# A change to a kernel

A Trainium2 kernel in Tile. Each change is traced through the code before it is run; then its result is given, and at the end why.

## The inputs

From the reference program:

~~~python
D_MODEL = 2048
BATCH = 1
SEQ = 256
DEPTH = 1
S5_WIDTH = D_MODEL // 2
S5_GROUP = 16
S5_GROUPS = S5_WIDTH // S5_GROUP
S5_STATE = 64
S5_DT_MIN = 0.001
S5_DT_MAX = 0.1
DN_HEADS = 8
DN_DK = 128
DN_DV = 128
DN_QK_WIDTH = DN_HEADS * DN_DK
DN_V_WIDTH = DN_HEADS * DN_DV
DN_CONV = 4
DN_CHUNK = 64
DN_DT_MIN = 0.001
DN_DT_MAX = 0.1
FFN_DIM = 5632
FFN_CONV = 3
NORM_EPS = 1e-6
OFF_U = S5_WIDTH
OFF_QKV = OFF_U + 2 * DN_QK_WIDTH + DN_V_WIDTH
OFF_Z = OFF_QKV + DN_V_WIDTH
OFF_BETA = OFF_Z + DN_HEADS
OFF_ALPHA = OFF_BETA + DN_HEADS
OFF_GS = OFF_ALPHA + D_MODEL
N_IN = OFF_GS + D_MODEL
SPLITS = [OFF_U, OFF_QKV, OFF_Z, OFF_BETA, OFF_ALPHA, OFF_GS]
HEAD_DIM_A = 64
HQ_A = 16
HKV_A = 4
GQA_GROUP = HQ_A // HKV_A
WINDOW = 128
ROPE_THETA = 10000.0
H_B = 4
DK_B = D_MODEL // 2 // H_B
DV_B = D_MODEL // H_B
GK_RANK = 16
GK_NORMALIZER = 16.0
CHUNK = 64
D_FF = ((8 * D_MODEL // 3 + 255) // 256) * 256
CONV_WIDTH = 3
EPS = 1e-6
Q_A = HQ_A * HEAD_DIM_A
QK_B = H_B * DK_B
def setup_inputs(seed=0):
    out = dict(first_inputs(seed))
    for name, value in second_inputs(seed + 1).items():
        if name != "x":
            out[name + "_2"] = value
    return out
def setup_inputs(seed=0):
    import zlib
    import numpy as np
    out = dict(_drawn_inputs(seed))
    spreads = {}
    factors = {'mix_norm_w': 3.919,
     's5_log_dt': 35.352,
     's5_a_re': 64.0,
     's5_a_im': 35.064,
     's5_b_re': 48.536,
     's5_b_im': 50.488,
     's5_c_re': 49.088,
     's5_c_im': 49.408,
     'dn_norm_w': 7.907,
     'ffn_norm_w': 3.538,
     'mix_norm_pre_2': 5.133,
     'mix_norm_post_2': 8.0,
     'attn_sinks_2': 64.0,
     'b_gk_2': 4.35,
     'gla_norm_2': 8.0,
     'ffn_norm_pre_2': 21.259,
     'ffn_norm_post_2': 34.486,
     'conv_b_2': 21.312}
    for name, (base, spread) in spreads.items():
        noise = np.random.default_rng([zlib.crc32(name.encode()), seed]).standard_normal(out[name].shape)
        drawn = base * np.exp(spread * noise) if base else spread * noise
        out[name] = jnp.asarray(drawn.astype(out[name].dtype))
    for name, factor in factors.items():
        out[name] = (out[name] * factor).astype(out[name].dtype)
    return out
~~~

## The kernel

This version passes the check below. Parts that the changes do not touch are left out, as marked.

~~~python
import numpy as np
import concourse.bass as bass
import concourse.tile as tile
from concourse import mybir
F32 = mybir.dt.float32
F32R = mybir.dt.float32r
I32 = mybir.dt.int32
A = mybir.AluOpType
AF = mybir.ActivationFunctionType
PSUM = bass.MemoryType.PSUM
DRAM = bass.MemoryType.DRAM
P = 128
L = 256
DM = 2048
KT = DM // P
EPS = 1e-6
NEG = -1.0e30
MAGIC = 12582912.0
PI2 = float(np.float32(6.2831849))
HALF_FF = 22
class Job:
    def __init__(self, name, kt, groups, form="F", k0=0):
        self.name, self.kt, self.groups, self.form, self.k0 = name, kt, groups, form, k0
def _pair(base, n):
    return [[base + 2 * i, base + 2 * i + 1] for i in range(n // 2)]
WIDE = [[4 * i + n for n in range(4)] for i in range(3)] + [[12, 13], [14, 15]]
# ... lines 27 to 58 left out
SOURCE = {
# ... lines 60 to 72 left out
JOB_SRC = {j: s for s, js in SOURCE.items() for j in js}
def chunk_list(job):
    out = []
    for gi, g in enumerate(job.groups):
        step = 16 // len(g)
        for k in range(0, job.kt, step):
            out.append((gi, k, min(step, job.kt - k)))
    return out
def pack_offsets():
    off, sizes = {}, {}
    for j in job_list():
        src = JOB_SRC[j.name]
        at = sizes.get(src, 0)
        for gi, k, nk in chunk_list(j):
            off[j.name, gi, k] = at
            at += P * nk * P * len(j.groups[gi])
        sizes[src] = at
    return off, sizes
QA_HEADS = [0, 4, 1, 5, 2, 6, 3, 7, 8, 12, 9, 13, 10, 14, 11, 15]
def tile_columns(src, w):
    if src == "w_in":
        pad = np.zeros((w.shape[0], P), w.dtype)
        pad[:, 0:8] = w[:, 5120:5128]
        pad[:, 32:40] = w[:, 5128:5136]
        return [w[:, :1024], pad, w[:, 1024:5120], w[:, 5136:]]
    if src == "w_in_2":
        pad = np.zeros((w.shape[0], P), w.dtype)
        pad[:, :16] = w[:, 5632:5648]
        qa = w[:, :1024].reshape(-1, 16, 64)[:, QA_HEADS].reshape(-1, 1024)
        return [qa, w[:, 1024:5632], pad, w[:, 5648:]]
    return [w]
def pack_weights(src, w):
    off, sizes = pack_offsets()
    w = np.ascontiguousarray(w[0])
# ... lines 107 to 109 left out
    tiles = []
# ... lines 111 to 124 left out
def cols(v):
    return np.ascontiguousarray(v.reshape(-1, P).T)
def taps(w):
    k, c = w.shape
    return w.reshape(k, c // P, P).transpose(2, 1, 0).reshape(P, -1)
def rows8(v):
    out = np.zeros((P, 1), v.dtype)
    out[:8, 0] = v
    return out
PV = [
# ... lines 135 to 138 left out
PV_OFF = {}
# ... lines 140 to 143 left out
PV_N = _n
def s5_state(v):
    return np.ascontiguousarray(v.reshape(32, P).T)
def s5_blocks(v):
    out = np.zeros((2, 64, 32, 2, 16), v.dtype)
    v = v.reshape(32, 2, 64, 16)
    for e in range(2):
        out[e, :, :, e, :] = v[:, e].transpose(1, 0, 2)
    return out.reshape(P, 1024)
def constants():
    i = np.arange(P)
    c = {}
    c["ident"] = np.eye(P, dtype=np.float32)
    c["ones"] = np.ones((P, P), np.float32)
    z = np.zeros((P, 16), np.float32)
    z[:, 7] = 1
    c["pick"] = z
    c0 = np.concatenate([c["ident"], c["ones"], z], 1)
    tri = np.where(i[:, None] <= i[None, :], 0.0, NEG)
    a = [tri, np.zeros((P, P))]
    for n in (16, 32, 64):
        bi, bj = i[:, None] // n, i[None, :] // n
        a.append(-((bi == bj + 1) & (bi % 2 == 1)).astype(np.float32))
    a.append(np.broadcast_to(2 * np.arange(P), (P, P)))
    a.append((i[:, None] // 16 == i[None, :] // 16).astype(np.float32))
    ca = np.concatenate(a, 1).astype(np.float32)
    q, kk = i[:, None], i[None, :]
    m = [np.where(kk > q, 0.0, NEG), np.where(kk <= q, 0.0, NEG)]
    m.append(((q // 64 == kk // 64) & (q <= kk)).astype(np.float32))
    m.append(np.broadcast_to((np.arange(L) % 64 != 0), (P, L)))
    sw = np.zeros((P, P))
    for d in range(P):
        if d % 64 < 32:
            sw[d + 32, d] = -1
        else:
            sw[d - 32, d] = 1
    m.append(sw)
    inv = np.float32(10000.0) ** (-np.arange(0, 64, 2, dtype=np.float32) / np.float32(64))
    m.append(inv[i % 32][:, None])
    cb = np.concatenate(m, 1).astype(np.float32)
    return c0, ca, cb
C0_N = 272
CA_N = 768
CB_N = 769
def pieces(v, n):
    out = []
    for _ in range(n):
        m, e = np.frexp(v)
        p = float(np.ldexp(np.trunc(m * 4096), e - 12))
        out.append(p)
        v -= p
    return out, float(v)
class StopBuild(Exception):
    pass
class Kern:
    def __init__(self, tc, ap, taps=None, stop=None):
        self.tc, self.ap, self.nc = tc, ap, tc.nc
        self.taps, self.stop = taps or {}, stop
        self.V, self.S, self.G, self.T = self.nc.vector, self.nc.scalar, self.nc.gpsimd, self.nc.tensor
        self.off, _ = pack_offsets()
        self.jobs = {j.name: j for j in job_list()}
        self.bg = []
        self.rate = {}
        self.fg = []
        self.forced = {}
    def tt(self, out, a, b, op, eng=None):
        (eng or self.V).tensor_tensor(out=out, in0=a, in1=b, op=op)
    def ts(self, out, a, s1, op0, s2=None, op1=None, eng=None):
        kw = {} if op1 is None else dict(op1=op1)
        (eng or self.V).tensor_scalar(out=out, in0=a, scalar1=s1, scalar2=s2, op0=op0, **kw)
    def stt(self, out, a, s, b, op0, op1):
        self.V.scalar_tensor_tensor(out=out, in0=a, scalar=s, in1=b, op0=op0, op1=op1)
    def act(self, out, a, f, scale=1.0, bias=0.0, accum=None):
        kw = {} if accum is None else dict(accum_out=accum)
        self.S.activation(out, a, f, bias=bias, scale=scale, **kw)
    def dma(self, out, a):
        self.nc.sync.dma_start(out, a)
    def tap(self, name, t):
        if name in self.taps:
            self.dma(self.taps[name], t)
    def sbt(self, shape, dt=F32, tag=None, bufs=1, name=None):
        return self.sb.tile(shape, dt, tag=tag, bufs=bufs, name=name or tag)
    def bank(self, i):
        return self.banks[i][:]
    def pv(self, name, i=0, n=1):
        o, _ = PV_OFF[name]
        return self.pvt[:, o + i:o + i + n]
    def step(self):
        for lst in (self.fg, self.bg):
            for g in list(lst):
                try:
                    for _ in range(self.rate.get(id(g), 1)):
                        next(g)
                except StopIteration:
                    lst.remove(g)
    def finish(self, g, why):
        n = 0
        while g in self.bg or g in self.fg:
            self.step()
            n += 1
        if n:
            self.forced[why] = n
    def flush(self):
        while self.fg:
            for g in list(self.fg):
                try:
                    next(g)
                except StopIteration:
                    self.fg.remove(g)
    def spawn(self, g, rate=1):
        self.bg.append(g)
        self.rate[id(g)] = rate
        return g
    MOD_EVERY = {"wout": 2, "up1a": 11, "dw1a": 2, "up1b": 11, "dw1b": 2, "qb": 2, "kb": 2, "vb": 2, "og": 2, "ga": 2, "gb": 2, "wba": 2, "wbb": 2, "wout2": 2}
    def plan(self, names):
# ... lines 259 to 277 left out
        self.dma_at = self.split_at = self.part = 0
    def fetch(self, upto, part=None):
        while self.dma_at < min(upto, len(self.chunks)):
            j, gi, k, nk, nf = self.chunks[self.dma_at]
# ... lines 282 to 327 left out
    def run(self, name, rhs, evac, ready=None):
# ... lines 329 to 332 left out
        T = self.T
        cur = None
        while u < len(self.units) and self.chunks[self.units[u][0]][0] is j:
# ... lines 336 to 342 left out
            if k == 0:
                cur = self.pmain.tile([P, 2, 512], F32, tag="main", bufs=2, name="main")
# ... lines 345 to 369 left out
            if k + nk == j.kt:
                self.fg.append(evac(gi, cur))
    def halves(self, ps, nf=2, out=None):
        lo = self.sbt([P, 2, L], F32, "evlo", 1, "evlo")
        out = self.sbt([P, 2, L], F32, "ev", 3, "ev") if out is None else out
        self.S.copy(lo[:, :nf], ps[:, :nf, L:])
        self.tt(out[:, :nf], ps[:, :nf, :L], lo[:, :nf], A.add)
        return out
    def rsqrt(self, y, x, t):
        self.ts(t.bitcast(I32), x.bitcast(I32), 1, A.logical_shift_right)
        self.ts(y.bitcast(I32), t.bitcast(I32), -1.0, A.mult, 1597463007.0, A.add)
        self.ts(x, x, -0.5, A.mult)
        n = x.shape[1]
        for _ in range(3):
            if n <= 2:
                for c in range(n):
                    c = slice(c, c + 1)
                    self.stt(t[:, c], y[:, c], x[:, c], y[:, c], A.mult, A.mult)
            else:
                self.tt(t, y, y, A.mult)
                self.tt(t, t, x, A.mult)
            self.stt(y, t, 1.5, y, A.add, A.mult)
    def roundn(self, out, a, m=MAGIC, eng=None):
        self.ts(out, a, m, A.add, m, A.subtract, eng)
# ... lines 394 to 406 left out
    def turns(self, th, tmp, hi=None):
# ... lines 408 to 432 left out
        else:
            self.roundn(r, acc)
            self.tt(th, acc, r, A.subtract)
    def token_rows(self, bank, col, acc, n=1):
        for h in range(2):
            self.T.matmul(bank[:, col + h:col + h + 1], acc[:, h * P:h * P + P], self.ones[:, 0:1], start=True, stop=True)
    def spread(self, bank, at, r, dg):
        for h in range(2):
            self.ts(dg[:, h], self.ident, r[:, h:h + 1], A.mult)
        for h in range(2):
            self.T.matmul(bank[:, at + h * P:at + h * P + P], self.ones, dg[:, h], start=True, stop=True)
    def build(self, ctx):
        tc, ap = self.tc, self.ap
        self.RAWB, self.HB = 3, 4
        self.sb = ctx.enter_context(tc.tile_pool(name="sb", bufs=1))
        self.pmain = ctx.enter_context(tc.tile_pool(name="pmain", bufs=2, space=PSUM))
        self.pbg = ctx.enter_context(tc.tile_pool(name="pbg", bufs=1, space=PSUM))
        self.banks = [self.pbg.tile([P, 512], F32, name="bank%d" % i) for i in range(4)]
        self.dr = ctx.enter_context(tc.tile_pool(name="dr", bufs=1, space=DRAM))
        names = [j.name for j in job_list()]
        if self.stop:
            names = names[:names.index(self.stop) + 1]
        self.plan(names)
        self.pvt = self.sbt([P, PV_N], F32, "pv")
        c0 = self.c0 = self.sbt([P, C0_N], F32, "c0")
        self.dma(self.pvt[:, 0:16], ap["pv"][:, 0:16])
        self.ident, self.ones, self.pick = c0[:, 0:128], c0[:, 128:256], c0[:, 256:272]
        self.xs = self.sbt([P, KT, 512], F32R, "xs")
        self.R = self.sbt([P, L], F32, "R")
        self.ss = [self.sbt([P, 2, 8], F32, f"ss{i}") for i in range(2)]
        self.sm = self.sbt([P, 16], F32, "sm")
        self.mod = self.sbt([P, 96], F32, "mod")
        try:
# ... lines 466 to 469 left out
    def dram(self, name, shape):
        return self.dr.tile(shape, F32, tag=name, name=name, bufs=1)
    def xrhs(self, k):
        return self.xs[:, k, :]
    def split_scaled(self, k, x, w):
        hi, lo = self.xs[:, k, 0:L], self.xs[:, k, L:]
        self.act(hi, x, AF.Copy, scale=w)
        self.stt(lo, x, w, hi.bitcast(F32), A.mult, A.subtract)
    def split_into(self, dst, x, scale=1.0):
        hi, lo = dst[:, 0:L], dst[:, L:]
        self.act(hi, x, AF.Copy, scale=scale)
        if scale == 1.0:
            self.tt(lo, x, hi.bitcast(F32), A.subtract)
        else:
            self.stt(lo, x, scale, hi.bitcast(F32), A.mult, A.subtract)
    def rsqrt_mean(self, out, sums):
        sm = self.sm
        self.V.tensor_reduce(out=sm[:, 0:2], in_=sums, op=A.add, axis=mybir.AxisListType.X)
        self.ts(sm[:, 0:2], sm[:, 0:2], 1.0 / DM, A.mult, EPS, A.add)
        self.rsqrt(out, sm[:, 0:2], sm[:, 2:4])
    def row_scale(self, r):
        dg = self.sbt([P, 2, P], F32, "dg")
        self.spread(self.bank(2), 0, r, dg)
        self.S.copy(self.R, self.bank(2)[:, 0:L])
    def square_sums(self, x, sums, quick=False):
        n = x.shape[2]
        for h in range(2):
            t = self.tmp[:, 2560 + 512 * h:2560 + 512 * h + n]
            if quick and h:
                self.V.tensor_tensor_reduce(t, x[:, h], x[:, h], 1.0, 0.0, A.mult, A.add, sums[:, h:h + 1])
            else:
                self.act(t, x[:, h], AF.Square, accum=sums[:, h:h + 1])
    def tiles(self, name, g):
        t = self.jobs[name].groups[g]
        return slice(P * t[0], P * t[-1] + P)
    def to_features(self, i, x):
        b = [self.bank(2 * (i % 2) + n)[:, 0:L] for n in range(2)]
        for n in range(2):
            for h in range(2):
                self.T.transpose(b[n][:, P * h:P * h + P], x[:, h, P * n:P * n + P], self.ident)
        return b
    def rbc(self, n):
        return self.R.unsqueeze(1).to_broadcast([P, n, L])
    def block1(self):
        ap, sm = self.ap, self.sm
        V, S, G, T = self.V, self.S, self.G, self.T
        self.big = self.sbt([P, 11264], F32, "big")
        self.X = self.sbt([P, 4096], F32, "X")
        self.ys32 = self.sbt([P, 4096], F32, "ysp")
        self.small = self.sbt([P, 2048], F32, "small")
        self.tmp = self.sbt([P, 3584], F32, "tmp")
# ... lines 521 to 601 left out
        raw = self.halves(ps)
# ... lines 603 to 618 left out
    def ev_ba(self, g, ps):
        raw = self.halves(ps, 1)
        yield
        self.tt(self.ba, raw[:, 0], self.R, A.mult)
    def ev_qkv(self, t, ps):
        raw = self.halves(ps)
# ... lines 625 to 638 left out
    def ev_z(self, g, ps):
        raw = self.halves(ps)
        yield
        self.tt(raw, raw, self.rbc(2), A.mult)
        yield
        self.act(raw, raw, AF.Silu)
        yield
        yield
        self.dma(self.d_z[g], raw)
        self.z_done += 1
    def ev_gate(self, dst, g, ps):
        raw = self.halves(ps)
        yield
        self.tt(raw, raw, self.rbc(2), A.mult)
        yield
        self.act(raw, raw, AF.Tanh, scale=0.5)
        yield
        self.dma(dst[g], raw)
    def ev_glu(self, f, ps):
        gl = self.tmp[:, 3072 + L * (f % 2):3072 + L * (f % 2) + L]
        self.dma(gl, self.d_gs[f // 2][:, L * (f % 2):L * (f % 2) + L])
        raw = self.halves(ps)
        yield
        self.act(raw[:, 1], raw[:, 1], AF.Tanh, scale=0.5)
        yield
        self.stt(raw[:, 0], raw[:, 1], 1.0, raw[:, 0], A.add, A.mult)
        yield
        self.stt(raw[:, 0], gl, 1.0, raw[:, 0], A.add, A.mult)
        yield
        self.dma(self.d_m1[f], raw[:, 0])
    def merge_load(self, g):
        b = 1024 * (g % 2)
        t = self.tmp[:, b:b + 1024].rearrange("p (a k t) -> p a k t", a=2, t=L)
        self.dma(t[:, 0], self.d_gdn[g].rearrange("p (k t) -> p k t", t=L))
        self.dma(t[:, 1], self.d_m1[2 * g:2 * g + 2].rearrange("k p t -> p k t"))
        self.ml = getattr(self, "ml", {})
        self.ml[g] = t
    def ev_dnp(self, g, ps):
        if g < 7:
            self.merge_load(g + 1)
        t = self.ml.pop(g)
        raw = self.halves(ps)
        yield
        self.stt(raw, t[:, 0], 1.0, raw, A.add, A.mult)
        yield
        self.stt(raw, raw, 2.0, t[:, 1], A.mult, A.add)
        yield
        for i in range(2):
            self.split_into(self.xm[:, 2 * g + i], raw[:, i], 0.25)
    def ev_wout(self, g, ps):
        c = self.tiles("wout", g)
        x = self.x[:, :, c]
        self.tt(x, x, ps[:, :, :x.shape[2]], A.add)
        yield
        self.square_sums(x, self.ss[0][:, :, g])
        for i in range(c.start // L, c.stop // L):
            b = self.to_features(i, self.x[:, :, L * i:L * i + L])
            yield
            for n in range(2):
                self.split_scaled(2 * i + n, b[n], self.pv("ffnw", 2 * i + n))
            yield
    def s5_task(self):
        ap, V, S, G, T = self.ap, self.V, self.S, self.G, self.T
        sp = self.small[:, 0:1280].rearrange("p (a n) -> p a n", n=32)
        c = [sp[:, i] for i in range(40)]
        tmp = self.tmp
# ... lines 705 to 726 left out
        e, k, sg, ph, p2, a = c[10:16]
# ... lines 728 to 770 left out
        def b3(x):
            return x.rearrange("p (s n) -> p s n", n=32)
        def wcol(x):
            return x.unsqueeze(2).to_broadcast([P, 32, 32])
        crb, cib, arb, aib = wcol(cr), wcol(ci), wcol(cv), wcol(sv)
        br, bi = b3(braw[:, 0]), b3(braw[:, 1])
        (v0, w0), (v1, w1) = (tuple(x.rearrange("p (s e n) -> p e s n", e=2, n=32)[:, e] for e in range(2)) for x in wide)
        t3 = b3(tmp[:, 2048:3072])
        c0, c1, c2, c3 = (cmat[:, i] for i in range(4))
        self.ts(c1, c1, -1.0, A.mult)
        def cmul(o, o2, x, y, p, q, op, op2):
            self.tt(o, x, p, A.mult)
            self.tt(t3, y, q, A.mult)
            yield
            self.tt(o, o, t3, op)
            yield
            self.tt(o2, y, p, A.mult)
            self.tt(t3, x, q, A.mult)
            yield
            self.tt(o2, o2, t3, op2)
            yield
# ... lines 792 to 833 left out
        for j in range(8):
            while self.u_done <= j // 2:
                yield
            cs, sn = (cs0, sn0) if j % 2 == 0 else (cs1, sn1)
            bt = bts[j // 4]
            u, ue = self.u[:, j], us[j % 2]
            self.dma(ue, bass.AP(self.d_u.tensor, 32768 * j, [[P, P], [16384, 2], [1, P]]))
            yield
            yield
            for hf in range(2):
                for i in range(2):
                    s = slice(64 * i, 64 * i + 64)
                    for ri in range(2):
                        o = self.bank(i)[:, P * ri:P * ri + P]
                        T.matmul(o, bt[s, j % 4, 2 * hf + ri], ue[s, hf], start=True, stop=True)
                yield
                for i in range(2):
                    n = 2 * hf + i
                    pri = self.bank(i)[:, 0:L].rearrange("p (r t) -> p r t", r=2)
                    for o, y in ((t13, cs), (t42, sn)):
                        self.tt(o[:, :, n], pri, y[:, n:n + 1].to_broadcast([P, 2, P]), A.mult)
                yield
            self.tt(t1, t1, t2, A.add)
# ... lines 857 to 891 left out
    def dn_task(self):
        V, S, G, T = self.V, self.S, self.G, self.T
        self.small = self.sbt([P, 2048], F32, "small")
        sm, tmp, big, X = self.small, self.tmp, self.big, self.X
        rows = sm[0:8, 0:768]
        g0, g1, beta = rows[:, 0:L], rows[:, L:384], rows[:, 384:640]
        ax, tr, ea = sm[0:8, 768:1024], sm[0:8, 1024:1280], sm[0:8, 1280:1281]
        rows16 = sm[0:16, 1288:1544]
        tokc = sm[:, 1544:1576].rearrange("p (a h) -> p a h", h=8)
        n32, x32, t32 = (sm[:, 1576 + 32 * i:1608 + 32 * i] for i in range(3))
        tri = self.pc[:, 0:P]
        lvl = [self.pc[:, 256 + P * i:384 + P * i] for i in range(3)]
        diag = self.pc[:, 640:768]
        self.dma(diag, self.ap["ca"][:, CA_N:CA_N + P])
        h3 = lambda t, n: t.rearrange("p (h n) -> p h n", n=n)
        LT = [h3(big[:, 6144:7680], 384), h3(X[:, 0:1536], 384)]
        AT = [h3(big[:, 7680:9216], 384), h3(X[:, 1536:3072], 384)]
        TD = [h3(big[:, 9216:10240], P), h3(big[:, 2048:3072], P)]
        TT = [h3(big[:, 10240:11264], P), h3(big[:, 3072:4096], P)]
        q, k, v = (self.qkv[:, 8 * i:8 * i + 8] for i in range(3))
        d_row = self.dram("d_row", [8, 1280])
        d_lt = self.dram("d_lt", [P, 2048])
        d_t = self.dram("d_t", [P, L])
        d_tt = self.dram("d_tt", [P, L])
        def pick(h):
            return self.pick[:, 7 - h:15 - h]
        self.act(beta, self.ba[0:8], AF.Tanh, scale=0.5)
        S.copy(ax, self.ba[32:40])
        yield
        self.ts(beta, beta, 0.5, A.mult, 0.5, A.add)
        self.ts(ax, ax, self.pv("dtb")[0:8], A.add)
        yield
        S.copy(rows[:, 640:768], beta[:, P:])
        self.act(tr, ax, AF.Abs)
        self.act(tr, tr, AF.Exp, scale=-1.0)
        self.act(ea, self.pv("alog")[0:8], AF.Exp)
        yield
        self.ts(tr, tr, 1.0, A.add)
        yield
        self.act(tr, tr, AF.Ln)
        yield
        self.stt(ax, ax, 0.0, tr, A.max, A.add)
        self.ts(ax, ax, ea, A.mult, -1.0, A.mult)
        one = self.ones[0:8, 0:1]
        V.tensor_tensor_scan(g0, one.to_broadcast([8, L]), ax, 0.0, A.mult, A.add)
        V.tensor_tensor_scan(g1, one.to_broadcast([8, P]), ax[:, P:], 0.0, A.mult, A.add)
        self.dma(d_row[:, 0:768], rows)
        yield
        bt = self.bank(2)
        for i, x in enumerate((g0[:, 0:P], g1, beta[:, 0:P], beta[:, P:])):
            T.transpose(bt[:, 8 * i:8 * i + 8], x, self.ident[0:8, 0:8])
        yield
        V.tensor_copy(tokc, bt[:, 0:32].rearrange("p (a h) -> p a h", h=8))
        self.ts(tokc[:, 0:2], tokc[:, 0:2], -1.0, A.mult)
        bs = self.bank(3)
        for i, x in enumerate((q, k)):
            for h in range(0, 8, 2):
                sq = tmp[:, 256 * h % 1024:256 * h % 1024 + 512].rearrange("p (k t) -> p k t", t=L)
                self.act(sq, x[:, h:h + 2], AF.Square)
                yield
                for n in range(2):
                    T.matmul(bs[0:8, L * i:L * i + L], pick(h + n), sq[:, n], start=h + n == 0, stop=h + n == 7)
        yield
        sums = tmp[0:8, 1024:1536]
        S.copy(sums, bs[0:8])
        yield
        for i in range(2):
            for hf in range(2):
                c = 16 * hf + 8 * i
                T.transpose(bt[:, c:c + 8], sums[:, L * i + P * hf:L * i + P * hf + P], self.ident[0:8, 0:8])
        yield
        self.ts(x32, bt[:, 0:32], EPS, A.add)
        self.rsqrt(n32, x32, t32)
        nq = n32.rearrange("p (f x h) -> p f x h", f=2, x=2)[:, :, 0]
        self.ts(nq, nq, float(P ** -0.5), A.mult)
        yield
        for hf in range(2):
            T.transpose(bt[0:16, P * hf:P * hf + P], n32[:, 16 * hf:16 * hf + 16], self.ident)
        yield
        S.copy(rows16, bt[0:16, 0:L])
        self.dma(d_row[:, 768:1024], rows16[8:16])
        self.dma(d_row[:, 1024:1280], rows16[0:8])
        yield
        def broadcast(h):
            r = tmp[:, 1280 * (h % 2):1280 * (h % 2) + 1280]
            self.dma(r, bass.AP(d_row.tensor, 1280 * h, [[0, P], [1, 1280]]))
            return r
# ... lines 979 to 1035 left out
        for B in range(2):
# ... lines 1037 to 1040 left out
        Y = [h3(tmp[:, 1536 + 512 * i:2048 + 512 * i], P) for i in range(2)]
# ... lines 1042 to 1060 left out
        def together(gens):
            gens = list(gens)
            while gens:
                for g in list(gens):
                    try:
                        next(g)
                    except StopIteration:
                        gens.remove(g)
                yield
# ... lines 1070 to 1074 left out
        def tail(B):
# ... lines 1076 to 1094 left out
            for p2 in range(2):
                bo = h3((b0, b1)[p2], L)
                for i in range(2):
                    hb = 2 * p2 + i
                    T.matmul(bo[:, i], vh[0][:, hb], AT[B][:, hb, 0:L], start=True, stop=False)
                    T.matmul(bo[:, i, P:], vh[1][:, hb], AT[B][:, hb, L:], start=False, stop=True)
                z = h3((tmp[:, 2560:3072], tmp[:, 1024:1536])[p2], L)
                self.dma(z, h3(self.d_z[2 * B + p2], L))
                zs.append(z)
                yield
                sq = h3(tmp[:, 512 * p2:512 * p2 + 512], L)
                sqs.append(sq)
                self.act(sq, bo, AF.Square)
                S.copy(q[:, 4 * B + 2 * p2:4 * B + 2 * p2 + 2], bo)
                yield
            for hb in range(4):
                T.matmul(b0[0:8, 0:L], pick(hb), sqs[hb // 2][:, hb % 2], start=hb == 0, stop=hb == 3)
            yield
            x8, t8, r8 = ((ax, tr, sm[0:8, 1288:1544]), (sm[0:8, 0:256], sm[0:8, 256:512], sm[0:8, 512:768]))[B]
            self.ts(x8, b0[0:8, 0:L], 1.0 / P, A.mult, EPS, A.add)
            self.rsqrt(r8, x8, t8)
            yield
            for p2 in range(2):
                br = h3((b0, b1)[p2], L)
                for i in range(2):
                    hb = 2 * p2 + i
                    T.matmul(br[:, i], self.ident[0:8, hb:hb + 1].to_broadcast([8, P]), r8, start=True, stop=True)
                a = 4 * B + 2 * p2
                o = q[:, a:a + 2]
                self.stt(o, o, self.pv("dnnorm"), zs[p2], A.mult, A.mult)
                yield
                self.tt(o, o, br, A.mult)
                yield
        for B in range(2):
            yield from tail(B)
    def ffn(self, b):
        for h in "ab":
            act = self.sbt([P, HALF_FF, 512], F32R, "big", name="act" + b + h)
            done = set()
            self.run("up" + b + h, self.xrhs, lambda g, ps: self.ev_up(b, 22 * (h == "b") + g, g, act, done, ps))
            self.run("dw" + b + h, lambda k: act[:, k], lambda g, ps: self.ev_down(b + h, g, ps), lambda k: k in done)
        self.flush()
    def ev_up(self, b, f, i, act, done, ps):
        raw = self.halves(ps)
# ... lines 1139 to 1176 left out
        row = (self.frow if w == "1b" else self.grow)[:, c].unsqueeze(1).to_broadcast(x.shape)
# ... lines 1178 to 1204 left out
    def along_rows(self, v, name, tag):
        b, t = self.bank(3)[0:16, 0:P], self.tmp[0:16, 3328:3456]
        self.T.transpose(b, v, self.ident)
        self.S.copy(t, b)
        d = self.dram("d_" + name, [16, P])
        self.dma(d, t)
        row = self.sbt([P, DM], F32, tag, name=name)
        self.dma(row, bass.AP(d.tensor, 0, [[0, P], [1, DM]]))
        return row
    def modulation(self, i):
        assert self.mods >= 16 * i + 16, (self.mods, i)
        m = self.mod[:, 16 * i:16 * i + 16]
        self.tt(m, m, self.pv("bmod", 16 * i, 16), A.add)
        return m
    def block2(self):
        ap = self.ap
        V, S, G, T = self.V, self.S, self.G, self.T
        self.pc = self.sbt([P, CB_N], F32, "pc", name="pcb")
        self.dma(self.pc, ap["cb"])
        sm = self.sm
# ... lines 1225 to 1236 left out
        def residual():
            for h in range(2):
                for c in range(0, DM, 512):
                    x = self.x[:, h, c:c + 512]
                    self.ts(x, x, sm[:, 4 + h:5 + h], A.mult)
                    self.dma(d_x[:, h, c:c + 512], x)
                    yield
            self.tap("x1", self.x)
        self.fg.append(residual())
        self.big = self.sbt([P, 11264], F32, "big", name="big2")
        big, X = self.big, self.X
        three = lambda t: t.rearrange("p (k t) -> p k t", t=L)
        self.qb, self.kb, self.gb = (three(big[:, 2048 * i:2048 * i + 2048]) for i in range(3))
        self.vb = big[:, 6144:10240].rearrange("p (h n) -> p h n", h=2)
        self.wgk = big[0:16, 10240:11264]
        self.qa, self.ka = three(X[:, 0:2048]), three(X[:, 2048:2560])
        self.va = X[:, 2560:3072].rearrange("p (h n) -> p h n", h=2)
        self.cs, self.sn = X[:, 3072:3328], X[:, 3328:3584]
        self.gklr = X[0:16, 3584:3840]
        self.dma(self.wgk, ap["wgk"])
        self.d_og = self.dram("d_og", [8, P, 512])
        self.d_ga = self.dram("d_ga", [8, P, 512])
        self.d_gb = self.dram("d_gb", [8, P, 512])
        self.d_m2 = self.dram("d_m2", [8, P, 512])
        self.ya = self.sbt([P, 8, 512], F32R, "ysp", name="ya")
        self.run("qa", self.xrhs, lambda g, ps: self.ev_plain(self.qa[:, 2 * g:2 * g + 2], ps))
        self.run("ka", self.xrhs, lambda g, ps: self.ev_plain(self.ka, ps))
        self.run("va", self.xrhs, lambda g, ps: self.ev_tokens(self.va, ps))
        self.flush()
        at = self.spawn(self.attention_task())
# ... lines 1267 to 1319 left out
        for i in range(4):
            c = slice(512 * i, 512 * i + 512)
            for h in range(2):
                x, o = self.x[:, h, c], x2[:, h, c]
                self.stt(o, x, r1[:, h:h + 1], o, A.mult, A.add)
                self.dma(ap["out"][:, h, c], o)
    def ob(self, k):
        h, t = divmod(k, 4)
        return (self.qb if t < 2 else self.kb)[:, 2 * h + t % 2]
    def ev_plain(self, out, ps):
        self.halves(ps, out=out)
        return
        yield
    def ev_tokens(self, out, ps):
        self.S.copy(out, ps[:, :, 0:L])
        return
        yield
    def ev_gk(self, g, ps):
        raw = self.halves(ps, 1)
        yield
        self.G.tensor_copy(self.gklr, raw[0:16, 0])
    def ev_og(self, g, ps):
        raw = self.halves(ps)
        yield
        t = self.tmp[:, 1536 + 512 * (g % 2):2048 + 512 * (g % 2)].rearrange("p (k t) -> p k t", t=L)
        self.act(t, raw, AF.Tanh, scale=0.5)
        yield
        self.stt(t, t, 1.0, raw, A.add, A.mult)
        yield
        self.dma(self.d_og[g], t)
    def ev_gate2(self, dst, g, ps):
        raw = self.halves(ps)
        yield
        self.act(raw, raw, AF.Tanh, scale=0.5)
        yield
        self.dma(dst[g], raw)
    def load(self, g, srcs):
        b = 1536 + 1024 * (g % 2)
        t = self.tmp[:, b:b + 512 * len(srcs)].rearrange("p (a k t) -> p a k t", a=len(srcs), t=L)
        for i, s in enumerate(srcs):
            self.dma(t[:, i], s[g].rearrange("p (k t) -> p k t", t=L))
        self.ml = getattr(self, "ml", {})
        self.ml[g] = t
    def ev_wba(self, g, ps):
        if g < 7:
            self.load(g + 1, [self.d_ga])
        t = self.ml.pop(g)
        raw = self.halves(ps)
        yield
        self.stt(raw, t[:, 0], 1.0, raw, A.add, A.mult)
        yield
        self.dma(self.d_m2[g], raw)
    def ev_wbb(self, g, ps):
        if g < 7:
            self.load(g + 1, [self.d_gb, self.d_m2])
        t = self.ml.pop(g)
        raw = self.halves(ps)
        yield
        self.stt(raw, t[:, 0], 1.0, raw, A.add, A.mult)
        yield
        self.tt(self.merged[:, 2 * g:2 * g + 2], raw, t[:, 1], A.add)
    def ev_wout2(self, g, ps):
        c = self.tiles("wout2", g)
        x = self.x[:, :, c]
        ps = ps[:, :, :x.shape[2]]
        self.square_sums(ps, self.ss[0][:, :, g])
        self.tt(x, ps, self.grow[:, c].unsqueeze(1).to_broadcast(x.shape), A.mult)
        return
        yield
    def attention_task(self):
        V, S, G, T = self.V, self.S, self.G, self.T
        tmp, pc, X = self.tmp, self.pc, self.X
# ... lines 1392 to 1411 left out
        for x in [self.ka] + [self.qa[:, 2 * i:2 * i + 2] for i in range(4)]:
            bk = self.bank(0).rearrange("p (k t) -> p k t", t=L)
            for i in range(2):
                T.matmul(bk[:, i], swap, x[:, i], start=True, stop=True)
            yield
            self.tt(tt, bk, snb, A.mult)
            self.tt(x, x, csb, A.mult)
            yield
            yield
            self.tt(x, x, tt, A.add)
            yield
        self.tap("qa", X[:, 0:2048])
        sm = self.sbt([P, 24], F32, "asm")
        for t in range(8):
            pp = [tmp[:, 384 * e:384 * e + 384] for e in range(2)]
            pt = [tmp[:, 768 + 384 * e:1152 + 384 * e] for e in range(2)]
            kt = t // 4
            bs = [self.bank(0), self.bank(1)]
            for e in range(2):
                s = slice(64 * e, 64 * e + 64)
                T.matmul(bs[e][:, 0:P], self.qa[s, t, 0:P], self.ka[s, kt, 0:P], start=True, stop=True)
                T.matmul(bs[e][:, P:384], self.qa[s, t, P:], self.ka[s, kt], start=True, stop=True)
            yield
            m, nm, den, es = (sm[:, 4 * i:4 * i + 4] for i in range(4))
            for e in range(2):
                sink = self.pv("sinks", 2 * t + e)
                V.tensor_tensor_reduce(pp[e][:, 0:P], bs[e][:, 0:P], mask[:, P:], 0.125, sink, A.add, A.max, m[:, 2 * e:2 * e + 1])
                V.tensor_tensor_reduce(pp[e][:, P:], bs[e][:, P:384], mask, 0.125, sink, A.add, A.max, m[:, 2 * e + 1:2 * e + 2])
                yield
            self.ts(nm, m, -1.0, A.mult)
            yield
            for e in range(2):
                for i, s in ((0, slice(0, P)), (1, slice(P, 384))):
                    c = 2 * e + i
                    self.act(pp[e][:, s], pp[e][:, s], AF.Exp, bias=nm[:, c:c + 1], accum=den[:, c:c + 1])
# ... lines 1447 to 1450 left out
            for e in range(2):
                for i, s in ((0, slice(0, P)), (1, slice(P, 384))):
                    c = 2 * e + i
                    self.ts(pp[e][:, s], pp[e][:, s], den[:, c:c + 1], A.mult)
            yield
            bo = self.bank(3)
            bt = [self.bank(2), self.bank(0)]
            for e in range(2):
                for i in range(3):
                    T.transpose(bt[e][:, P * i:P * i + P], pp[e][:, P * i:P * i + P], self.ident)
            yield
            for e in range(2):
                S.copy(pt[e], bt[e][:, 0:384])
            yield
            for e in range(2):
                s = slice(64 * e, 64 * e + 64)
                v = slice(64 * (2 * kt + e), 64 * (2 * kt + e) + 64)
                T.matmul(bo[s, 0:L], self.va[:, 0, v], pt[e][:, 0:L], start=True, stop=False)
                T.matmul(bo[s, P:L], self.va[:, 1, v], pt[e][:, L:384], start=False, stop=True)
            yield
            self.split_into(self.ya[:, t], bo[:, 0:L])
            yield
    def gla_task(self):
        V, S, G, T = self.V, self.S, self.G, self.T
        tmp, pc, X = self.tmp, self.pc, self.X
        gmask = pc[:, 256:384].bitcast(I32)
        smask = pc[:, 384:640]
        g = self.gb
        for i in range(4):
            bk = self.bank(i % 2).rearrange("p (k t) -> p k t", t=L)
            for n in range(2):
                t = 2 * i + n
                T.matmul(bk[:, n], self.wgk[:, P * t:P * t + P], self.gklr, start=True, stop=True)
            yield
            for n in range(2):
                t = 2 * i + n
                self.act(g[:, t], bk[:, n], AF.Identity, bias=self.pv("bgk", t))
            yield
        ln = X[:, 0:2048].rearrange("p (k t) -> p k t", t=L)
        for i in range(4):
            s = slice(2 * i, 2 * i + 2)
            self.act(ln[:, s], g[:, s], AF.Abs)
            self.act(ln[:, s], ln[:, s], AF.Exp, scale=-1.0)
# ... lines 1494 to 1496 left out
        for i in range(4):
            s = slice(2 * i, 2 * i + 2)
            self.act(ln[:, s], ln[:, s], AF.Ln)
        yield
# ... lines 1501 to 1512 left out
        AT = [X[:, 2560 + 384 * i:2944 + 384 * i] for i in range(2)]
# ... lines 1514 to 1517 left out
        sm = self.sbt([P, 24], F32, "asm")
        dg = self.sbt([P, 2, P], F32, "dg")
        for h in range(4):
# ... lines 1521 to 1546 left out
            for n in range(2):
                c = slice(P * n, P * n + P)
                for kk in range(2):
                    T.matmul(bd[:, c], f2[:, kk, c], f1[:, kk, c], start=kk == 0, stop=kk == 1)
            yield
            for kk in range(2):
                S.copy(qd[:, kk, 0:64], f3[:, kk, 64:128])
                self.ts(qd[:, kk, 64:128], f3[:, kk, 128:192], dc[:, kk, 1:2], A.mult)
                self.ts(qd[:, kk, 128:192], f3[:, kk, 192:256], d12[:, kk:kk + 1], A.mult)
            yield
            for kk in range(2):
                S.copy(f1[:, kk, 0:64], f3[:, kk, 128:192])
                self.ts(f1[:, kk, 64:128], f3[:, kk, 192:256], dc[:, kk, 2:3], A.mult)
            a = AT[h % 2]
            for n in range(2):
                V.copy_predicated(a[:, L * n:L * n + P], gmask, bd[:, P * n:P * n + P])
            yield
            for o, lt, rh in (
                (bc[0:64, 64:256], lambda kk: f4[:, kk, 0:64], lambda kk: qd[:, kk, 0:192]),
                (bc[64:128, 128:256], lambda kk: f4[:, kk, 64:128], lambda kk: f1[:, kk, 0:128]),
                (bc[0:64, 320:384], lambda kk: f4[:, kk, 128:192], lambda kk: f3[:, kk, 192:256]),
            ):
                for kk in range(2):
                    T.matmul(o, lt(kk), rh(kk), start=kk == 0, stop=kk == 1)
            yield
            S.copy(a[0:64, 64:256], bc[0:64, 64:256])
            S.copy(a[64:128, 128:256], bc[64:128, 128:256])
            S.copy(a[0:64, 320:384], bc[0:64, 320:384])
            yield
            bo = [self.bank(2), self.bank(3)]
            for t in range(4):
                o = bo[t // 2][:, L * (t % 2):L * (t % 2) + L]
                v = slice(512 * h + P * t, 512 * h + P * t + P)
                T.matmul(o, self.vb[:, 0, v], a[:, 0:L], start=True, stop=False)
                T.matmul(o[:, P:], self.vb[:, 1, v], a[:, L:], start=False, stop=True)
                if t % 2:
                    yield
            sq = [w[0], w[1]]
            for i, o in enumerate((q, k)):
                b2 = bo[i].rearrange("p (k t) -> p k t", t=L)
# ... lines 1587 to 1642 left out
def kernel(**inputs):
# ... lines 1644 to 1648 left out
    for name, a in arrays(inputs).items():
        feed["in_" + name] = a
        ap[name] = nc.dram_tensor("in_" + name, a.shape, mybir.dt.from_np(a.dtype), kind="ExternalInput").ap()
    ap["out"] = nc.dram_tensor("out_y", (P, 2, DM), F32, kind="ExternalOutput").ap()
# ... lines 1653 to 1659 left out
~~~

## The check

Each version is built for the chip and then run in the instruction-level simulator with its race detector on. The run must end, and the outputs must be finite and agree with the reference within bounds. A version can fail by a data race, a semaphore race, a deadlock, NaN or inf, wrong values, a read of memory that it has not written, or a refusal by the build. The simulator fills memory that was never written with NaN and refuses most reads of bytes that still belong to an earlier tile. Tile gives a tile its slot at its first write; tiles of one tag take their slots in the order in which the code first writes them, while other ready work may be reordered; a deadlock over slots is found when the kernel is built.

## Change 1, to the kernel above

~~~diff
--- before.py
+++ after.py
@@ -97,7 +97,8 @@
         return [w[:, :1024], pad, w[:, 1024:5120], w[:, 5136:]]
     if src == "w_in_2":
         pad = np.zeros((w.shape[0], P), w.dtype)
-        pad[:, :16] = w[:, 5632:5648]
+        for i in range(4):
+            pad[:, 32 * i:32 * i + 16] = w[:, 5632:5648]
         qa = w[:, :1024].reshape(-1, 16, 64)[:, QA_HEADS].reshape(-1, 1024)
         return [qa, w[:, 1024:5632], pad, w[:, 5648:]]
     return [w]
@@ -155,8 +156,8 @@
     c = {}
     c["ident"] = np.eye(P, dtype=np.float32)
     c["ones"] = np.ones((P, P), np.float32)
-    z = np.zeros((P, 16), np.float32)
-    z[:, 7] = 1
+    z = np.zeros((P, 64), np.float32)
+    z[:, 31] = 1
     c["pick"] = z
     c0 = np.concatenate([c["ident"], c["ones"], z], 1)
     tri = np.where(i[:, None] <= i[None, :], 0.0, NEG)
@@ -182,7 +183,7 @@
     m.append(inv[i % 32][:, None])
     cb = np.concatenate(m, 1).astype(np.float32)
     return c0, ca, cb
-C0_N = 272
+C0_N = 320
 CA_N = 768
 CB_N = 769
 def pieces(v, n):
@@ -456,7 +457,7 @@
         self.pvt = self.sbt([P, PV_N], F32, "pv")
         c0 = self.c0 = self.sbt([P, C0_N], F32, "c0")
         self.dma(self.pvt[:, 0:16], ap["pv"][:, 0:16])
-        self.ident, self.ones, self.pick = c0[:, 0:128], c0[:, 128:256], c0[:, 256:272]
+        self.ident, self.ones, self.pick = c0[:, 0:128], c0[:, 128:256], c0[:, 256:320]
         self.xs = self.sbt([P, KT, 512], F32R, "xs")
         self.R = self.sbt([P, L], F32, "R")
         self.ss = [self.sbt([P, 2, 8], F32, f"ss{i}") for i in range(2)]
@@ -841,9 +842,9 @@
             yield
             yield
             for hf in range(2):
-                for i in range(2):
-                    s = slice(64 * i, 64 * i + 64)
-                    for ri in range(2):
+                for ri in range(2):
+                    for i in range(2):
+                        s = slice(64 * i, 64 * i + 64)
                         o = self.bank(i)[:, P * ri:P * ri + P]
                         T.matmul(o, bt[s, j % 4, 2 * hf + ri], ue[s, hf], start=True, stop=True)
                 yield
@@ -913,8 +914,6 @@
         d_lt = self.dram("d_lt", [P, 2048])
         d_t = self.dram("d_t", [P, L])
         d_tt = self.dram("d_tt", [P, L])
-        def pick(h):
-            return self.pick[:, 7 - h:15 - h]
         self.act(beta, self.ba[0:8], AF.Tanh, scale=0.5)
         S.copy(ax, self.ba[32:40])
         yield
@@ -945,22 +944,23 @@
         self.ts(tokc[:, 0:2], tokc[:, 0:2], -1.0, A.mult)
         bs = self.bank(3)
         for i, x in enumerate((q, k)):
-            for h in range(0, 8, 2):
-                sq = tmp[:, 256 * h % 1024:256 * h % 1024 + 512].rearrange("p (k t) -> p k t", t=L)
-                self.act(sq, x[:, h:h + 2], AF.Square)
-                yield
-                for n in range(2):
-                    T.matmul(bs[0:8, L * i:L * i + L], pick(h + n), sq[:, n], start=h + n == 0, stop=h + n == 7)
-        yield
-        sums = tmp[0:8, 1024:1536]
-        S.copy(sums, bs[0:8])
+            for r in range(2):
+                sq = tmp[:, 0:1024].rearrange("p (k t) -> p k t", t=L)
+                for n in range(0, 4, 2):
+                    self.act(sq[:, n:n + 2], x[:, 4 * r + n:4 * r + n + 2], AF.Square)
+                yield
+                for j in range(4):
+                    T.matmul(bs[32 * j:32 * j + 32, L * i:L * i + L], self.pick[:, 31 - r:63 - r], sq[:, j], start=r == 0, stop=r == 1)
+        yield
+        sums = tmp[:, 1024:1536]
+        S.copy(sums, bs)
         yield
         for i in range(2):
             for hf in range(2):
-                c = 16 * hf + 8 * i
-                T.transpose(bt[:, c:c + 8], sums[:, L * i + P * hf:L * i + P * hf + P], self.ident[0:8, 0:8])
-        yield
-        self.ts(x32, bt[:, 0:32], EPS, A.add)
+                c = P * (2 * hf + i)
+                T.transpose(bt[:, c:c + P], sums[:, L * i + P * hf:L * i + P * hf + P], self.ident)
+        yield
+        self.ts(x32.rearrange("p (a r j) -> p a r j", r=2, j=4), bt.rearrange("p (a j r) -> p a r j", j=4, r=32)[:, :, 0:2], EPS, A.add)
         self.rsqrt(n32, x32, t32)
         nq = n32.rearrange("p (f x h) -> p f x h", f=2, x=2)[:, :, 0]
         self.ts(nq, nq, float(P ** -0.5), A.mult)
@@ -1108,17 +1108,17 @@
                 S.copy(q[:, 4 * B + 2 * p2:4 * B + 2 * p2 + 2], bo)
                 yield
             for hb in range(4):
-                T.matmul(b0[0:8, 0:L], pick(hb), sqs[hb // 2][:, hb % 2], start=hb == 0, stop=hb == 3)
-            yield
-            x8, t8, r8 = ((ax, tr, sm[0:8, 1288:1544]), (sm[0:8, 0:256], sm[0:8, 256:512], sm[0:8, 512:768]))[B]
-            self.ts(x8, b0[0:8, 0:L], 1.0 / P, A.mult, EPS, A.add)
+                T.matmul(b0[32 * hb:32 * hb + 32, 0:L], self.ones[:, 0:32], sqs[hb // 2][:, hb % 2], start=True, stop=True)
+            yield
+            x8, t8, r8 = ((sm[:, 768:1024], sm[:, 1024:1280], sm[:, 1288:1544]), (sm[:, 0:256], sm[:, 256:512], sm[:, 512:768]))[B]
+            self.ts(x8, b0[:, 0:L], 1.0 / P, A.mult, EPS, A.add)
             self.rsqrt(r8, x8, t8)
             yield
             for p2 in range(2):
                 br = h3((b0, b1)[p2], L)
                 for i in range(2):
                     hb = 2 * p2 + i
-                    T.matmul(br[:, i], self.ident[0:8, hb:hb + 1].to_broadcast([8, P]), r8, start=True, stop=True)
+                    T.matmul(br[:, i], self.ident[:, 32 * hb:32 * hb + 1].to_broadcast([P, P]), r8, start=True, stop=True)
                 a = 4 * B + 2 * p2
                 o = q[:, a:a + 2]
                 self.stt(o, o, self.pv("dnnorm"), zs[p2], A.mult, A.mult)
@@ -1248,12 +1248,13 @@
         three = lambda t: t.rearrange("p (k t) -> p k t", t=L)
         self.qb, self.kb, self.gb = (three(big[:, 2048 * i:2048 * i + 2048]) for i in range(3))
         self.vb = big[:, 6144:10240].rearrange("p (h n) -> p h n", h=2)
-        self.wgk = big[0:16, 10240:11264]
+        self.wgk = big[:, 10240:10496]
         self.qa, self.ka = three(X[:, 0:2048]), three(X[:, 2048:2560])
         self.va = X[:, 2560:3072].rearrange("p (h n) -> p h n", h=2)
         self.cs, self.sn = X[:, 3072:3328], X[:, 3328:3584]
-        self.gklr = X[0:16, 3584:3840]
-        self.dma(self.wgk, ap["wgk"])
+        self.gklr = X[:, 3584:3840]
+        for i in range(4):
+            self.dma(self.wgk[32 * i:32 * i + 16], ap["wgk"][:, L * i:L * i + L])
         self.d_og = self.dram("d_og", [8, P, 512])
         self.d_ga = self.dram("d_ga", [8, P, 512])
         self.d_gb = self.dram("d_gb", [8, P, 512])
@@ -1337,7 +1338,7 @@
     def ev_gk(self, g, ps):
         raw = self.halves(ps, 1)
         yield
-        self.G.tensor_copy(self.gklr, raw[0:16, 0])
+        self.G.tensor_copy(self.gklr, raw[:, 0])
     def ev_og(self, g, ps):
         raw = self.halves(ps)
         yield
@@ -1427,10 +1428,11 @@
             pt = [tmp[:, 768 + 384 * e:1152 + 384 * e] for e in range(2)]
             kt = t // 4
             bs = [self.bank(0), self.bank(1)]
-            for e in range(2):
-                s = slice(64 * e, 64 * e + 64)
+            halves = [slice(64 * e, 64 * e + 64) for e in range(2)]
+            for e, s in enumerate(halves):
+                T.matmul(bs[e][:, P:384], self.qa[s, t, P:], self.ka[s, kt], start=True, stop=True)
+            for e, s in enumerate(halves):
                 T.matmul(bs[e][:, 0:P], self.qa[s, t, 0:P], self.ka[s, kt, 0:P], start=True, stop=True)
-                T.matmul(bs[e][:, P:384], self.qa[s, t, P:], self.ka[s, kt], start=True, stop=True)
             yield
             m, nm, den, es = (sm[:, 4 * i:4 * i + 4] for i in range(4))
             for e in range(2):
@@ -1462,11 +1464,11 @@
             for e in range(2):
                 S.copy(pt[e], bt[e][:, 0:384])
             yield
-            for e in range(2):
-                s = slice(64 * e, 64 * e + 64)
-                v = slice(64 * (2 * kt + e), 64 * (2 * kt + e) + 64)
-                T.matmul(bo[s, 0:L], self.va[:, 0, v], pt[e][:, 0:L], start=True, stop=False)
-                T.matmul(bo[s, P:L], self.va[:, 1, v], pt[e][:, L:384], start=False, stop=True)
+            vs = [slice(64 * (2 * kt + e), 64 * (2 * kt + e) + 64) for e in range(2)]
+            for e, s in enumerate(halves):
+                T.matmul(bo[s, 0:L], self.va[:, 0, vs[e]], pt[e][:, 0:L], start=True, stop=False)
+            for e, s in enumerate(halves):
+                T.matmul(bo[s, P:L], self.va[:, 1, vs[e]], pt[e][:, L:384], start=False, stop=True)
             yield
             self.split_into(self.ya[:, t], bo[:, 0:L])
             yield
@@ -1476,12 +1478,13 @@
         gmask = pc[:, 256:384].bitcast(I32)
         smask = pc[:, 384:640]
         g = self.gb
+        for n in range(2):
+            for i in range(4):
+                s = slice(32 * i, 32 * i + 16)
+                T.matmul(self.bank(i)[:, L * n:L * n + L], self.wgk[s, P * n:P * n + P], self.gklr[s], start=True, stop=True)
+        yield
         for i in range(4):
-            bk = self.bank(i % 2).rearrange("p (k t) -> p k t", t=L)
-            for n in range(2):
-                t = 2 * i + n
-                T.matmul(bk[:, n], self.wgk[:, P * t:P * t + P], self.gklr, start=True, stop=True)
-            yield
+            bk = self.bank(i).rearrange("p (k t) -> p k t", t=L)
             for n in range(2):
                 t = 2 * i + n
                 self.act(g[:, t], bk[:, n], AF.Identity, bias=self.pv("bgk", t))
@@ -1561,13 +1564,15 @@
             for n in range(2):
                 V.copy_predicated(a[:, L * n:L * n + P], gmask, bd[:, P * n:P * n + P])
             yield
-            for o, lt, rh in (
+            outs = (
                 (bc[0:64, 64:256], lambda kk: f4[:, kk, 0:64], lambda kk: qd[:, kk, 0:192]),
                 (bc[64:128, 128:256], lambda kk: f4[:, kk, 64:128], lambda kk: f1[:, kk, 0:128]),
                 (bc[0:64, 320:384], lambda kk: f4[:, kk, 128:192], lambda kk: f3[:, kk, 192:256]),
-            ):
+            )
+            for part in (outs[0:2], outs[2:]):
                 for kk in range(2):
-                    T.matmul(o, lt(kk), rh(kk), start=kk == 0, stop=kk == 1)
+                    for o, lt, rh in part:
+                        T.matmul(o, lt(kk), rh(kk), start=kk == 0, stop=kk == 1)
             yield
             S.copy(a[0:64, 64:256], bc[0:64, 64:256])
             S.copy(a[64:128, 128:256], bc[64:128, 128:256])
~~~

### Trace

**Step 1. Hunks.**
- a. `pad` repeats the 16 gate columns at 32i.
- b. `pick` becomes [128,64] with ones in column 31; `C0_N` is 320; the slice is `c0[:, 256:320]`.
- c. s5: `ri` outer, `i` inner; banks 0, 1.
- d. `pick(h)` is removed.
- e. q/k square sums: bank 3 by quadrants, `tmp[:, 0:1536]`, full transposes into bank 2, `x32` through 4-D views.
- f. tail: `b0` by quadrants; `x8, t8, r8` on 128 partitions; K=128 broadcast.
- g. `wgk` is [128,256] filled by four DMAs; `gklr` has 128 partitions.
- h. `ev_gk` copies all partitions.
- i, j. Attention matmuls are reordered (banks 0, 1, 3).
- k. gla gate matmuls use banks 0 to 3, row groups 32i.
- l. `bc` groups are interleaved.

**Step 2. a, b, d, g, h.** 128+128+64 = 320 matches `C0_N`, a growth of 192 bytes a partition. The DMA of `c0`, `pack_weights` and `arrays` are left out. Both printed calls of `pick(...)` are replaced in e and f. The old `wgk` was [16,1024], so the slices `L*i:L*i+L` end at 1024, and each destination is [16,256]. Rows 32i+16..32i+31 of `wgk` stay unwritten, and hunk k reads only `slice(32 * i, 32 * i + 16)`. `halves(ps, 1)` writes `out[:, :1]` on all partitions, so `raw[:, 0]` is written SBUF, legal for GpSimd. `gklr` rows 32i..32i+15 hold the same 16 gate rows through the repeated `pad`.

**Step 3. c.** Each matmul has `start=True, stop=True`. The order is bank 0, 1, 0, 1. Row tile 0 writes only bank 0 and row tile 64 only bank 1, so no bank takes two row tiles. The values are unchanged.

**Step 4. e, accumulation.** Does a `start` clear the bits of an open group? The Trainium skill, page "PSUM — Partial Sum Buffer", states that a first matmul clears written-bits, not data, over the bank times the quadrants it writes, and that groups in different quadrants are independent.
- i=0, r=0: j=0..3 start quadrants 0..3, columns 0:256. The lhsT `pick[:, 31:63]` has its ones in local column 0, so row 32j gets the sum of head j and the other 31 rows get zero.
- i=0, r=1: `pick[:, 30:62]` has ones in local column 1, so row 32j+1 gets head 4+j, added onto set bits, with `stop`.
- i=1: columns 256:512 start after the i=0 groups closed; their data stays.

All four matmuls have K=128, one row tile. All 128×512 values are written before `S.copy(sums, bs)`.

**Step 5. e, reuse of `sq`.** `tmp[:, 0:1024]` is rewritten every r. The activations of the next trip are traced after the four matmuls that read it, and Tile orders the write behind those reads. `sums` at 1024:1536 does not overlap.

**Step 6. e, index map.** `c = P * (2 * hf + i)` gives 0, 256, 128, 384, filling the 512 columns of bank 2 with fp32 transposes. Column of `bt` = 128a + 32j + r with a = 2hf+i. The output index is 8a + 4r + j = 16hf + 8i + head, since head = 4r+j. That equals the old `c = 16 * hf + 8 * i` plus head. After `p a r j`, `[:, :, 0:2]` slices r, so both sides are [128,4,2,4], three free dimensions within one partition row. The earlier read `V.tensor_copy(tokc, bt[:, 0:32]...)` is traced before these writes. Bank 2 columns 32:512 are newly written here; `row_scale` uses bank 2 in one unbroken piece with no yield, and its callers are left out.

**Step 7. f, operands.** Do the wider `x8, t8, r8` cover live data? `tokc` lies at 1544:1576 and `n32, x32, t32` at 1576:1672, beyond 1288:1544. The old ranges held `ax`, `tr`, `ea` (1280), `rows`, `rows16` on rows 0..15 only; `rows` has gone to `d_row`. Uses of `sm` rows 16..127 in the left-out lines cannot be seen. Each range is written before it is read: `ts(x8, b0[:, 0:L], ...)` writes 128 rows, and `rsqrt` writes `t` and then `y` whole. All inputs start at partition 0.

**Step 8. f, values.** `self.ones[:, 0:32]` puts the sum of head hb in all 32 rows of quadrant hb, so `b0[:, 0:L]` is fully written with non-negative sums plus EPS. The broadcast contracts over 128 rows, so a NaN in any row of `r8` would spread through 0×NaN; every row is a finite reciprocal root, which removes that. `ident[:, 32 * hb]` selects row 0, 32, 64, 96, each head hb. The overwrite of `bo` follows the traced `S.copy(q..., bo)`.

**Step 9. i.** Both matmuls per bank are single, on disjoint columns 128:384 and 0:128. Row tile 0 goes to bank 0 and row tile 64 to bank 1. The name `halves` is a local list and does not shadow `self.halves`.

**Step 10. j.** e=0 starts quadrants 0, 1 of bank 3; e=1 starts quadrants 2, 3, which leaves the bits of e=0 set. The two `start=False` matmuls add onto columns 128:256 of their own halves. K is 128 for all four.

**Step 11. k, values.** `wgk[32i.., P*n..]` is source column 256i + 128n = 128(2i+n) = `P * t`. Bank i, half n is read as `bk[:, n]` with `t = 2 * i + n`. The Trainium skill, page "TensorE: Matmul & The Clock Gate", requires the row position to match where both operands start, at 0/32/64/96; both use `s`. Row tile i writes only bank i, so different row tiles never share a bank.

**Step 12. k, banks 2 and 3 across a yield.** They now hold gate data over one `yield`, then through the activation loop. Can another user write them in that gap? Printed users are `attention_task` (banks 0, 1, 2, 3), `row_scale` (2) and `along_rows` (3). The old gla code held banks 0 and 1 across a yield, and attention holds `bs` in banks 0 and 1 across yields, so the two tasks cannot have been interleaved; hunk-independent, `ln` also overwrites `X[:, 0:2048]`, which is `qa`. `along_rows` is called from left-out lines of `block2`, `row_scale` from those of `block1`. The printed evacuators of block 2 use `pmain`. This place stays open only on unseen lines.

**Step 13. l.** Order: out0 kk0 (quadrants 0, 1, start), out1 kk0 (quadrants 2, 3, start), out0 kk1, out1 kk1. The zero regions are disjoint. out2 starts quadrants 0, 1 only after out0 stopped, on columns 320:384, clearing bits but keeping columns 64:256 for the copy.

**Step 14. Weighing.** No printed line gives a fault. The riskiest new access is the K=128 broadcast of `r8`, closed by the matmul into `b0[32 * hb:32 * hb + 32, 0:L]` filling every row. Next come the interleaved groups, closed by quadrant independence, and banks 2 and 3 in step 12. A builder refusal of position 96 or the 4-D PSUM view is the residual risk. The version is expected to pass.

Verdict before the run: it passes the check (chance of passing: 80 in 100).

### Result

The version passed the check. It also gave the right result on a Trainium2 chip.

## Why change 1 passed

A near version failed with a data race:

~~~text
PsumBankConflict: PSUM bank conflict (core 0): PE WRITE(bank0_64) and the earlier PE WRITE(bank0_64) both use PSUM bank 4, partitions 0-31, and nothing orders them: the earlier instruction is PE instruction #2379 and engine PE is only synchronized with PE instructions through #2356. PSUM collision: two Tensor Engine matmuls from different row tiles (stationary operands at SBUF partitions 0 and 32, tiling mode 32x128) write the same PSUM bank quadrant (partitions 0-127 and 0-127) without ordering. The PE array runs different row tiles of one tiling mode concurrently; on trn2 this is NRT error 1004 (PSUM_COLLISION) at 4 or more fp32 columns per matmul and silently wrong sums at 1-2 columns.
[cut]
~~~

From that version to this one:

~~~diff
--- before.py
+++ after.py
@@ -1115,10 +1115,9 @@
             self.rsqrt(r8, x8, t8)
             yield
-            for i in range(2):
-                for p2 in range(2):
-                    s = slice(64 * p2 + 32 * i, 64 * p2 + 32 * i + 32)
-                    T.matmul(h3((b0, b1)[p2], L)[:, i], self.ident[s, s.start:s.start + 1].to_broadcast([32, P]), r8[s], start=True, stop=True)
             for p2 in range(2):
                 br = h3((b0, b1)[p2], L)
+                for i in range(2):
+                    hb = 2 * p2 + i
+                    T.matmul(br[:, i], self.ident[:, 32 * hb:32 * hb + 1].to_broadcast([P, P]), r8, start=True, stop=True)
                 a = 4 * B + 2 * p2
                 o = q[:, a:a + 2]
~~~

The most fragile place is the broadcast of `r8` in `tail`, where two outputs, `br[:, 0]` and `br[:, 1]`, share one bank. The rule comes from the message, and the Trainium skill, page "PSUM — Partial Sum Buffer", agrees with it. Matmuls from different row tiles of one tiling mode run concurrently and must not write one bank quadrant unordered, even on disjoint columns.

The near version contracted over `s = slice(64 * p2 + 32 * i, 64 * p2 + 32 * i + 32)`. The tiles start at partitions 0, 64, 32, 96, so `b0` took tiles 0 and 32 and `b1` took tiles 64 and 96, each writing all 128 partitions. That matches "partitions 0 and 32, tiling mode 32x128". In the lines that differ, only the two `b0` writes start at partitions 0 and 32, so they are the pair, although the binding of `b0` is left out. With 256 columns per matmul, the chip would give error 1004 (not run).

The passing line uses `self.ident[:, 32 * hb:32 * hb + 1].to_broadcast([P, P])` against the whole of `r8`. With K=128 there are no separate row tiles. Every row of `r8` must then be finite, and `self.ones[:, 0:32]` fills each quadrant of `b0`.

The 32-row tiles in `gla_task` are safe because tile i writes only `self.bank(i)`.

The trace in hindsight. The forecast was right. Steps 8 and 11 decided it. Step 8 noted "contracts over 128 rows" but tested only NaN, never the row-tile rule that the near version broke.

Step 7 is false in "old ranges held ... `ea` (1280)": column 1280 lies between 1024:1280 and 1288:1544, outside every range. Step 12's "Printed users are" omits `to_features`, `dn_task` and `gla_task`'s own `bo`, which all use banks 2 and 3.

Steps 2, 6, 7 and 12 rested on left-out lines. The build accepted position 96 and the 4-D PSUM view, and the chip run gave the right result with both. The step 12 gap raised no race.

To carry over. When a change packs matmuls into row tiles (operands sliced at partitions 0/32/64/96), list the start partition and output bank quadrant of each matmul. Each row tile of one tiling mode needs its own bank quadrant or explicit ordering, and a full K=128 contraction avoids the conflict, but its values are right only if every contracted row is written and finite.
